# A change to a kernel

A Trainium2 kernel in Tile. Each change is traced through the code before it is run; then its result is given, and at the end why.

## The inputs

From the reference program:

~~~python
D_MODEL = 1024
BATCH = 1
SEQ = 256
DEPTH = 1
A_HEADS = 8
A_HEAD_DIM = 64
A_WIDTH = A_HEADS * A_HEAD_DIM
MOBA_BLOCK = 256
MOBA_TOPK = 3
MOBA_Q_CHUNK = 32
B_HEADS = 8
B_NOPE = 64
B_ROPE = 32
B_V = 64
B_WIDTH = B_HEADS * B_V
Q_LORA = 256
KV_LORA = 128
MLA_Q_BLOCK = 128
PEER_HEADS = 8
PEER_NKEYS = 128
PEER_EXPERTS = PEER_NKEYS * PEER_NKEYS
PEER_HALF = 128
PEER_QDIM = 2 * PEER_HALF
PEER_TOPK = 16
PEER_TOKEN_CHUNK = 128
ROPE_THETA = 10000.0
RMS_EPS = 1e-6
IN_WIDTHS = (A_WIDTH, A_WIDTH, A_WIDTH, Q_LORA, KV_LORA, B_ROPE, D_MODEL, D_MODEL)
IN_TOTAL = 3 * A_WIDTH + Q_LORA + KV_LORA + B_ROPE + 2 * D_MODEL
kernel_name = "hybrid_moba_mla_peer_block"
_drawn_inputs = setup_inputs
def setup_inputs(seed: int = 0) -> dict:
    key = jax.random.key(seed)
    ks = jax.random.split(key, 20)
    f32 = jnp.float32
    L = DEPTH
    def nrm(k, shape, scale):
        return jax.random.normal(k, shape, f32) * scale
    def gain(k, shape):
        return 1.0 + 0.02 * jax.random.normal(k, shape, f32)
    x = jax.random.normal(ks[0], (BATCH, SEQ, D_MODEL), f32)
    positions = jnp.broadcast_to(jnp.arange(SEQ, dtype=jnp.int32), (BATCH, SEQ))
    return {
        "x": x,
        "positions": positions,
        "mix_norm_g": gain(ks[1], (L, D_MODEL)),
        "w_in": nrm(ks[2], (L, D_MODEL, IN_TOTAL), D_MODEL ** -0.5),
        "q_norm_g": gain(ks[3], (L, Q_LORA)),
        "w_q_up": nrm(ks[4], (L, Q_LORA, B_HEADS * (B_NOPE + B_ROPE)), Q_LORA ** -0.5),
        "kv_norm_g": gain(ks[5], (L, KV_LORA)),
        "w_kv_up": nrm(ks[6], (L, KV_LORA, B_HEADS * (B_NOPE + B_V)), KV_LORA ** -0.5),
        "w_branch_a": nrm(ks[7], (L, A_WIDTH, D_MODEL), A_WIDTH ** -0.5),
        "w_branch_b": nrm(ks[8], (L, B_WIDTH, D_MODEL), B_WIDTH ** -0.5),
        "w_out": nrm(ks[9], (L, D_MODEL, D_MODEL), D_MODEL ** -0.5),
        "ffn_norm_g": gain(ks[10], (L, D_MODEL)),
        "w_peer_query": nrm(ks[11], (L, D_MODEL, PEER_HEADS * PEER_QDIM), D_MODEL ** -0.5),
        "peer_sub_keys_1": nrm(ks[12], (L, PEER_HEADS, PEER_NKEYS, PEER_HALF), PEER_HALF ** -0.5),
        "peer_sub_keys_2": nrm(ks[13], (L, PEER_HEADS, PEER_NKEYS, PEER_HALF), PEER_HALF ** -0.5),
        "peer_expert_u": nrm(ks[14], (L, PEER_EXPERTS, D_MODEL), D_MODEL ** -0.5),
        "peer_expert_v": nrm(ks[15], (L, PEER_EXPERTS, D_MODEL), (PEER_HEADS * PEER_TOPK) ** -0.5),
        "final_norm_g": gain(ks[16], (D_MODEL,)),
    }
def setup_inputs(seed=0):
    import zlib
    import numpy as np
    out = dict(_drawn_inputs(seed))
    spreads = {}
    factors = {'mix_norm_g': 8.0,
     'q_norm_g': 8.0,
     'kv_norm_g': 8.0,
     'ffn_norm_g': 45.906,
     'final_norm_g': 8.203}
    for name, (base, spread) in spreads.items():
        noise = np.random.default_rng([zlib.crc32(name.encode()), seed]).standard_normal(out[name].shape)
        drawn = base * np.exp(spread * noise) if base else spread * noise
        out[name] = __import__('jax').numpy.asarray(drawn.astype(out[name].dtype))
    for name, factor in factors.items():
        out[name] = (out[name] * factor).astype(out[name].dtype)
    return out
~~~

## The kernel

This version passes the check below. Parts that the changes do not touch are left out, as marked.

~~~python
import math
from contextlib import ExitStack
import ml_dtypes
import numpy as np
import concourse.bass as bass
import concourse.tile as tile
from concourse import mybir
from concourse._compat import with_exitstack
F32 = mybir.dt.float32
F32R = mybir.dt.float32r
BF = mybir.dt.bfloat16
U32 = mybir.dt.uint32
I32 = mybir.dt.int32
AF = mybir.ActivationFunctionType
OP = mybir.AluOpType
AX = mybir.AxisListType
P = 128
T = 256
NT = 2
D = 1024
ND = 8
H = 8
EPS = 1e-6
NEG = -1.0e30
NA = 7
NCAND = 16 + 8 * NA + 8
CHUNKS = (416, 512, 512, 512, 512, 512, 512, 512)
SCALE_A = 1.0 / math.sqrt(64)
SCALE_B = 1.0 / math.sqrt(96)
NLA = 14
NLA1 = 7
C_ID, C_FREQ, C_W = 0, 128, 176
B_ID, B_MASK, B_I16, B_IOTA, B_W = 0, 128, 384, 640, 1664
@with_exitstack
def block_kernel(ctx, tc, consts, constb, pos, x, g_mix, g_ffn, g_fin, w_in, g_q, w_qup, g_kv, w_kvup,
                 w_ba, w_bb, w_out, w_pq, keys, exp_u, exp_v, out):
    nc = tc.nc
    V, S, G, PE = nc.vector, nc.scalar, nc.gpsimd, nc.tensor
    ctx.enter_context(tc.manual_schedule())
    per = ctx.enter_context(tc.tile_pool(name="per", bufs=1))
    wp = ctx.enter_context(tc.tile_pool(name="wp", bufs=4))
    ps = ctx.enter_context(tc.tile_pool(name="ps", bufs=1, space=bass.MemoryType.PSUM))
    dram = ctx.enter_context(tc.tile_pool(name="dram", bufs=1, space=bass.MemoryType.DRAM))
    def acc():
        return ps.tile([P, 512], F32, name="acc", tag="acc", bufs=4)
    def sct():
        return ps.tile([P, 512], F32, name="sc", tag="sc", bufs=2)
    def trt():
        return ps.tile([P, 512], F32, name="tr", tag="tr", bufs=2)
    units = []
    def add(ap, w):
        units.append((ap, w))
        return len(units) - 1
    def flat_units(t, off, n, w):
        return [add(t[:, off + u * w: off + (u + 1) * w], w) for u in range(n)]
    def chunk_units(c):
        return flat_units(w_in, sum(CHUNKS[:c]) * 8, 4, 2 * CHUNKS[c])
    U_C = {c: chunk_units(c) for c in range(3)}
    U_QUP = flat_units(w_qup, 0, 2, 768)
    U_KVUP = flat_units(w_kvup, 0, 1, 1024)
    for c in range(3, 8):
        U_C[c] = chunk_units(c)
    U_BA = [flat_units(w_ba, 2048 * hf, 2, 1024) for hf in range(2)]
    U_BB = [flat_units(w_bb, 2048 * hf, 2, 1024) for hf in range(2)]
    U_OUT = {}
# ... lines 66 to 70 left out
    U_Q, U_U, U_V = {}, {}, {}
    def add_q(h):
        for c in range(2 * h, 2 * h + 2):
            units.append((w_pq[c * P:(c + 1) * P, :], 1024))
            U_Q[c] = len(units) - 1
    def add_u(j):
        units.append((exp_u[j], 1024))
        U_U[j] = len(units) - 1
    for h in range(H):
        add_q(h)
    for j in range(NLA):
        add_u(j)
    for j in range(P):
        if j + NLA < P:
            add_u(j + NLA)
        units.append((exp_v[:, j, :], 1024))
        U_V[j] = len(units) - 1
    lo_eng = {i: True for c in range(4, 8) for i in U_C[c]}
    lo_eng.update({i: True for hf in range(2) for i in U_BA[hf]})
    lo_eng.update({U_Q[i]: True for i in range(16)})
    lo_eng.update({U_U[j]: True for j in range(NLA + 1)})
    raw, split = {}, {}
    state = {"dma": 0, "split": 0, "end": len(units), "cap": U_V[0]}
    def emit_dma():
        i = state["dma"]
        if i >= state["end"]:
            return
        ap, w = units[i]
        raw[i] = wp.tile([P, 1024], F32, name="raw")
        nc.sync.dma_start(raw[i][:, :w], ap)
        state["dma"] += 1
    def emit_split():
        i = state["split"]
        if i >= state["end"]:
            return
        while state["dma"] <= min(i + 3, state["cap"] - 1):
            emit_dma()
        ap, w = units[i]
        r = raw.pop(i)
        hi = wp.tile([P, 1024], F32R, name="hi")
        lo = wp.tile([P, 1024], F32R, name="lo")
        S.activation(hi[:, :w], r[:, :w], AF.Copy)
        e = G if lo_eng.get(i) else V
        e.tensor_tensor(lo[:, :w], r[:, :w], hi[:, :w].bitcast(F32), op=OP.subtract)
        split[i] = (hi, lo)
        state["split"] += 1
    def wget(i, ahead=2):
        while state["split"] <= min(i + ahead, state["cap"] - 1):
            emit_split()
        return split.pop(i)
    def mm3(o, sh, sl, mh, ml, start, stop):
        PE.matmul(o, sh, mh, start=start, stop=False)
        PE.matmul(o, sh, ml, start=False, stop=False)
        PE.matmul(o, sl, mh, start=False, stop=stop)
    cst = per.tile([P, C_W], F32, name="cst")
    ident = cst[:, C_ID:C_ID + P]
    cb = per.tile([P, B_W], BF, name="cb")
    identb = cb[:, B_ID:B_ID + P]
    maskb = cb[:, B_MASK:B_MASK + 2 * P]
    i16b = cb[:, B_I16:B_I16 + 256].rearrange("p (a k) -> p a k", a=16)
    iota8 = cb[:, B_IOTA:B_IOTA + 1024].rearrange("p (n t) -> p n t", t=8)
    small = per.tile([P, 64], F32, name="small")
    nc.gpsimd.memset(small[:, 63:64], -0.5)
    h2h = per.tile([P, ND, T], F32R, name="h2h")
    h2l = per.tile([P, ND, T], F32R, name="h2l")
    ijT = per.tile([P, 2, T], BF, name="ijT")
    gT = per.tile([P, T], F32, name="gT")
    x2d = dram.tile([T, D], F32, name="x2d")
    p1 = ExitStack()
    pb = p1.enter_context(tc.tile_pool(name="pb", bufs=1))
    def n4(name):
        return pb.tile([P, 1024], F32, name=name, tag="n4", bufs=8)
    def t8(name):
        return pb.tile([P, 8, T], F32R, name=name, tag="t8", bufs=4)
    xt = [n4("x0"), n4("x1")]
    gb = n4("gb")
    for hf in range(2):
        cs = slice(hf * 512, (hf + 1) * 512)
        nc.sync.dma_start(xt[0][:, cs], x[0:P, cs])
        nc.sync.dma_start(gb[:, cs], g_mix[:, cs].to_broadcast([P, 512]))
    nc.scalar.dma_start(cst, consts)
    emit_dma()
    nc.sync.dma_start(xt[1], x[P:2 * P, :])
    for _ in range(3):
        emit_dma()
    posi = pb.tile([P, NT], I32, name="posi")
    nc.gpsimd.dma_start(posi, pos)
    gqb = pb.tile([P, 384], F32, name="gqb")
    nc.gpsimd.dma_start(gqb[:, :256], g_q.to_broadcast([P, 256]))
    nc.gpsimd.dma_start(gqb[:, 256:], g_kv.to_broadcast([P, 128]))
    nc.gpsimd.dma_start(cb, constb)
    def rsqrt_mean(ss, n):
        G.tensor_scalar(ss, ss, 1.0 / n, EPS, op0=OP.mult, op1=OP.add)
        G.tensor_tensor(ss, ss, small[:, 63:64], op=OP.pow)
    def quad_T(src, dh, dl, t, b0, nb=4, scale=None, ps_=trt):
        tr = ps_()
        for b in range(nb):
            PE.transpose(tr[:, b * P:(b + 1) * P], src[:, b * P:(b + 1) * P], ident)
        tv = tr[:, :nb * P].rearrange("p (b n) -> p b n", b=nb)
        dst = (slice(None), slice(b0, b0 + nb), slice(t * P, (t + 1) * P))
        if scale is None:
            S.activation(dh[dst], tv, AF.Copy)
            V.tensor_tensor(dl[dst], tv, dh[dst].bitcast(F32), op=OP.subtract)
        else:
            S.activation(dh[dst], tv, AF.Copy, scale=scale)
            V.scalar_tensor_tensor(dl[dst], tv, scale, dh[dst].bitcast(F32), op0=OP.mult, op1=OP.subtract)
    hTh, hTl = t8("hTh"), t8("hTl")
    xg = [n4("xg") for _ in range(NT)]
    def gain_mul(t):
        for hf in range(2):
            cs = slice(hf * 512, (hf + 1) * 512)
            V.tensor_tensor(xg[t][:, cs], xt[t][:, cs], gb[:, cs], op=OP.mult)
    def gain_T(t):
        if t == 1:
            gain_mul(1)
        for hf in range(2):
            quad_T(xg[t][:, hf * 512:(hf + 1) * 512], hTh, hTl, t, 4 * hf)
        if t == 1:
            emit_split()
    gain_mul(0)
    rs1 = [small[:, t:t + 1] for t in range(NT)]
    def row_scales():
        for t in range(NT):
            junk = n4("junk")
            S.activation(junk, xt[t], AF.Square, accum_out=rs1[t])
            rsqrt_mean(rs1[t], D)
    def step(ids, u, nd, w, th, tl, tiles, before=None):
        hi, lo = wget(ids[u], 0 if before else 2)
        n = 2 if nd > 1 else 1
        for t in range(NT):
            if before:
                before(t)
            sl = slice(t * P, (t + 1) * P)
            for k in range(n):
                db = n * u + k
                mm3(tiles[t][:, :w], th[:, db, sl], tl[:, db, sl],
                    hi[:, k * w:(k + 1) * w], lo[:, k * w:(k + 1) * w], db == 0, db == nd - 1)
    def chunk(c, between=()):
        tiles = [acc(), acc()]
        for u in range(4):
            step(U_C[c], u, ND, CHUNKS[c], hTh, hTl, tiles, before=gain_T if c == u == 0 else None)
            if u < len(between):
                between[u]()
        return tiles
    def rope(dst, src, cs, sn, nh, half):
        tc_ = pb.tile([P, 512], F32, name="rc", tag="rc", bufs=2)
        ts_ = pb.tile([P, 512], F32, name="rs", tag="rs", bufs=2)
        w = nh * 2 * half
        sh = [P, nh, 2, half]
        s4 = src.rearrange("p h (z f) -> p h z f", z=2)
        V.tensor_tensor(tc_[:, :w].rearrange("p (h z f) -> p h z f", h=nh, z=2), s4,
                        cs[:, None, None, :].to_broadcast(sh), op=OP.mult)
        V.tensor_tensor(ts_[:, :w].rearrange("p (h z f) -> p h z f", h=nh, z=2), s4,
                        sn[:, None, None, :].to_broadcast(sh), op=OP.mult)
        c3 = tc_[:, :w].rearrange("p (h z) -> p h z", h=nh)
        s3 = ts_[:, :w].rearrange("p (h z) -> p h z", h=nh)
        G.tensor_tensor(dst[:, :, :half], c3[:, :, :half], s3[:, :, half:], op=OP.subtract)
        G.tensor_tensor(dst[:, :, half:], c3[:, :, half:], s3[:, :, :half], op=OP.add)
    posf = pb.tile([P, NT], F32, name="posf")
    V.tensor_copy(posf, posi)
    ang = pb.tile([P, NT, 48], F32, name="ang")
    kk = pb.tile([P, NT, 48], F32, name="kk")
    arg = pb.tile([P, 2, NT, 48], F32, name="arg")
    trig = pb.tile([P, 2, NT, 48], F32, name="trig")
    trs = pb.tile([P, 2, NT, 32], F32, name="trs")
    def angles():
        for t in range(NT):
            V.tensor_scalar(ang[:, t], cst[:, C_FREQ:C_FREQ + 48], posf[:, t:t + 1], None, op0=OP.mult)
        MAGIC = 1.5 * 2.0 ** 23
        C1 = 6.28125
        C2 = float(np.float32(np.round((2 * math.pi - C1) * 2 ** 20) / 2 ** 20))
        C3 = 2 * math.pi - C1 - C2
        for w in range(2):
# ... lines 244 to 253 left out
    def sines():
        S.activation(trig, arg, AF.Sin)
        for t in range(NT):
            V.tensor_scalar(trs[:, :, t], trig[:, :, t, :32], rs1[t], None, op0=OP.mult)
    lat = chunk(0, (lambda: None, row_scales, angles))
    sines()
    cTh = pb.tile([P, 3, T], F32R, name="cTh")
    cTl = pb.tile([P, 3, T], F32R, name="cTl")
    kpe = pb.tile([P, NT, 32], F32, name="kpe")
    cn = [n4("cn"), n4("cn")]
    def latent_sums(t):
        c = cn[t]
        S.activation(c[:, :416], lat[t][:, :416], AF.Copy, scale=rs1[t])
        for k, (a, b) in enumerate(((0, 256), (256, 384))):
            ss = small[:, 4 + 2 * t + k:5 + 2 * t + k]
            S.activation(c[:, 512 + a:512 + b], c[:, a:b], AF.Square, accum_out=ss)
            rsqrt_mean(ss, b - a)
    def latent_norm(t):
        c = cn[t]
        for k, (a, b) in enumerate(((0, 256), (256, 384))):
            ss = small[:, 4 + 2 * t + k:5 + 2 * t + k]
            V.scalar_tensor_tensor(c[:, 512 + a:512 + b], c[:, a:b], ss, gqb[:, a:b], op0=OP.mult, op1=OP.mult)
        rope(kpe[:, t:t + 1, :], c[:, None, 384:416], trig[:, 0, t, 32:48], trig[:, 1, t, 32:48], 1, 16)
# ... lines 277 to 279 left out
    qaT = pb.tile([P, 4, T], F32, name="qaT", tag="t4", bufs=4)
    kaT = pb.tile([P, 4, T], F32, name="kaT", tag="t4", bufs=4)
    def qa_evac(tiles, which):
        for t in range(NT):
            rope(qk_n[t][:, which * 512:(which + 1) * 512].rearrange("p (h z) -> p h z", h=H),
                 tiles[t].rearrange("p (h z) -> p h z", h=H), trs[:, 0, t], trs[:, 1, t], H, 32)
    def qa_T(which, dst):
        for t in range(NT):
            tr = trt()
            for b in range(4):
                PE.transpose(tr[:, b * P:(b + 1) * P],
                             qk_n[t][:, which * 512 + b * P:which * 512 + (b + 1) * P], ident)
            S.activation(dst[:, :, t * P:(t + 1) * P], tr.rearrange("p (b n) -> p b n", b=4), AF.Copy)
# ... lines 293 to 301 left out
    vb = [pb.tile([P, 512], F32, name="vb", tag="v", bufs=4) for _ in range(NT)]
    va = [pb.tile([P, 512], F32, name="va", tag="v", bufs=4) for _ in range(NT)]
    for hf in range(2):
        tiles = [acc(), acc()]
        hi, lo = wget(U_QUP[hf])
# ... lines 307 to 316 left out
    hi, lo = wget(U_KVUP[0])
# ... lines 318 to 332 left out
        S.activation(va[t], vps[t], AF.Copy, scale=rs1[t])
    qbT = t8("qbT")
    kbT = t8("kbT")
    def mla_T(src, dst, t, hf):
        tr = acc()
        for b in range(4):
            h = 4 * hf + b
            PE.transpose(tr[:96, b * P:(b + 1) * P], src[t][:, h * 96:(h + 1) * 96], ident)
        V.tensor_copy(dst.bitcast(F32)[:96, 4 * hf:4 * hf + 4, t * P:(t + 1) * P],
                      tr[:96].rearrange("p (b n) -> p b n", b=4))
    mla_steps = [(s, d, t, hf) for s, d in ((qb_n, qbT), (kb_n, kbT)) for t in range(NT) for hf in range(2)]
    ya = pb.tile([P, NT, 512], F32, name="ya", tag="y", bufs=2)
    yb = pb.tile([P, NT, 512], F32, name="yb", tag="y", bufs=2)
# ... lines 346 to 351 left out
    live = {}
    def att_a(i):
# ... lines 354 to 358 left out
        st = pb.tile([P, 8], F32, name="st", tag="st", bufs=4)
# ... lines 360 to 362 left out
        p = pb.tile([P, 384], F32, name="p", tag="p", bufs=2)
        S.activation(p[:, :128], s[:, 256:384], AF.Exp, bias=st[:, 2:3], scale=sc, accum_out=st[:, 4:5])
        S.activation(p[:, 128:], s[:, :256], AF.Exp, bias=st[:, 3:4], scale=sc, accum_out=st[:, 5:6])
        live[i] = (p, st)
    def att_b(i):
        p, st = live[i]
        tr = trt()
        for b in range(3):
            PE.transpose(tr[:, b * P:(b + 1) * P], p[:, b * P:(b + 1) * P], ident)
        pt = pb.tile([P, 384], F32, name="pt", tag="pt", bufs=2)
        V.tensor_copy(pt, tr[:, :384])
        live[i] = (pt, st, tr)
    def att_c(i):
        q, k, v, h, sc, y = heads[i]
        pt, st, tr = live.pop(i)
        hs = slice(h * 64, (h + 1) * 64)
        PE.matmul(tr[:, 384:448], pt[:, :128], v[0][:, hs], start=True, stop=True)
        PE.matmul(tr[:, 448:512], pt[:, 128:256], v[0][:, hs], start=True, stop=False)
        PE.matmul(tr[:, 448:512], pt[:, 256:384], v[1][:, hs], start=False, stop=True)
        V.reciprocal(st[:, 6:8], st[:, 4:6])
        V.tensor_tensor(y[:, :, hs], tr[:, 384:512].rearrange("p (t z) -> p t z", t=2),
                        st[:, 6:8, None].to_broadcast([P, 2, 64]), op=OP.mult)
    tg = [[pb.tile([P, 1024], F32, name=f"tg{g}{t}") for t in range(NT)] for g in range(2)]
# ... lines 386 to 388 left out
    def y_T(y, g, t):
        if t == 0:
            yT[g] = [pb.tile([P, 4, T], F32R, name=f"yT{g}{k}", tag="t4", bufs=4) for k in range(2)]
        quad_T(y[:, t], yT[g][0], yT[g][1], t, 0, ps_=acc)
    def gate_gen(c):
        tiles = [acc(), acc()]
        for u in range(4):
            step(U_C[4 + c], u, ND, 512, hTh, hTl, tiles)
            if u == 3:
                for t in range(NT):
                    S.activation(tg[c // 2][t][:, (c % 2) * 512:(c % 2 + 1) * 512], tiles[t], AF.Tanh,
                                 scale=rsh[:, t:t + 1])
            yield
    def branch_gen(g, hf):
        tiles = [acc(), acc()]
        cs = slice(hf * 512, (hf + 1) * 512)
        for u in range(2):
            step((U_BA, U_BB)[g][hf], u, 4, 512, yT[g][0], yT[g][1], tiles)
            if u == 1:
                for t in range(NT):
                    V.scalar_tensor_tensor(tg[g][t][:, cs], tg[g][t][:, cs], 1.0, tiles[t], op0=OP.add, op1=OP.mult)
                    if g == 1:
                        V.tensor_tensor(tg[1][t][:, cs], tg[1][t][:, cs], tg[0][t][:, cs], op=OP.add)
            yield
    def fillers():
        for c in range(4):
            yield from gate_gen(c)
        for hf in range(2):
            yield from branch_gen(0, hf)
    fill = fillers()
    def filler():
        next(fill, None)
    NHD = 2 * H
# ... lines 422 to 439 left out
    def merge_T(hf):
        for t in range(NT):
            quad_T(tg[1][t][:, hf * 512:(hf + 1) * 512], mTh, mTl, t, 4 * hf, scale=0.5)
    for _ in branch_gen(1, 0):
        pass
# ... lines 445 to 447 left out
    for _ in bb1:
        pass
    gb = n4("gb2")
    nc.gpsimd.dma_start(gb, g_ffn.to_broadcast([P, D]))
    wo = [[acc(), acc()], [acc(), acc()]]
    for hf in range(2):
        for u in range(2):
# ... lines 455 to 460 left out
    def residual(t, hf):
        cs = slice(hf * 512, (hf + 1) * 512)
        V.tensor_tensor(x2[t][:, cs], wo[hf][t], xt[t][:, cs], op=OP.add)
        S.activation(hg[t][:, cs], x2[t][:, cs], AF.Square, accum_out=ss2[:, 2 * hf + t:2 * hf + t + 1])
        ss = ss2[:, t:t + 1]
        if hf == 0:
            G.tensor_scalar(ss, ss, 1.0 / D, EPS, op0=OP.mult, op1=OP.add)
        else:
            V.scalar_tensor_tensor(ss, ss2[:, 2 + t:3 + t], 1.0 / D, ss, op0=OP.mult, op1=OP.add)
            G.tensor_tensor(ss, ss, small[:, 63:64], op=OP.pow)
    def h2_scale(t):
        for hf in range(2):
            cs = slice(hf * 512, (hf + 1) * 512)
            V.scalar_tensor_tensor(hg[t][:, cs], x2[t][:, cs], ss2[:, t:t + 1], gb[:, cs], op0=OP.mult, op1=OP.mult)
    wl = {(hf, u): wget(U_OUT[hf, 2 + u], 0) for hf in range(2) for u in range(2)}
    for t in range(NT):
        sl = slice(t * P, (t + 1) * P)
        for hf in range(2):
            for k in range(4):
                hi, lo = wl[hf, k // 2]
                cs = slice((k % 2) * 512, (k % 2 + 1) * 512)
                mm3(wo[hf][t], mTh[:, 4 + k, sl], mTl[:, 4 + k, sl], hi[:, cs], lo[:, cs], False, k == 3)
            residual(t, hf)
            if (t, hf) == (0, 1):
                emit_split()
            if (t, hf) == (1, 0):
                h2_scale(0)
# ... lines 488 to 492 left out
    for t in range(NT):
        nc.sync.dma_start(x2d[t * P:(t + 1) * P, :], x2[t])
    p1.close()
    mp = ctx.enter_context(tc.tile_pool(name="mp", bufs=1))
    gm = mp.tile([P, P, T], F32, name="gm")
    at = [0]
    def temp(cols):
        a = at[0]
        n = -(-cols // T)
        at[0] = a + n
        return gm[:, P - a - n:P - a, :].rearrange("p a b -> p (a b)")[:, :cols]
    HG = H // 2
    BT = [(t, g) for t in range(NT) for g in range(2)]
    def chk(ap):
        return ap.rearrange("p (c h k) -> p c h k", c=2, h=HG)
    kt = temp(2 * H * P).rearrange("p (c n) -> p c n", n=P)
    nc.sync.dma_start(kt, keys)
    mval = {b: chk(temp(P)) for b in BT}
    midx = {b: chk(temp(P).bitcast(U32)) for b in BT}
    cand = {b: temp(HG * NCAND).rearrange("p (h c) -> p h c", h=HG) for b in BT}
    bpos = {b: temp(HG * 16).bitcast(U32).rearrange("p (h k) -> p h k", h=HG) for b in BT}
    best = [temp(P).rearrange("p (h k) -> p h k", h=H) for _ in range(NT)]
    dec = {b: temp(6 * 64).rearrange("p (c k) -> p c k", c=6) for b in BT}
    oh = temp(1024).bitcast(BF).rearrange("p (h a k) -> p h a k", h=H, a=16)
    ix = {b: temp(P).bitcast(BF).rearrange("p (h z) -> p h z", z=2) for b in BT}
    ab = temp(64).bitcast(BF).rearrange("p (c h k) -> p c h k", c=2, h=HG)
    rep = [temp(P) for _ in range(2)]
    sel = [temp(3 * P).rearrange("p (c k) -> p c k", c=3) for _ in range(NT)]
    def gelu_pool(name):
        return mp.tile([P, T], F32, name=name, tag="s1", bufs=8)
    def u_mm(j):
        hi, lo = wget(U_U[j])
        s = sct()
        so = s[:, :T]
        for b in range(ND):
            bs = slice(b * P, (b + 1) * P)
            PE.matmul(so, hi[:, bs], h2h[:, b, :], start=b == 0, stop=False)
            PE.matmul(so, hi[:, bs], h2l[:, b, :], start=False, stop=False)
            PE.matmul(so, lo[:, bs], h2h[:, b, :], start=False, stop=b == ND - 1)
        return so
    def la_block(j):
        so = u_mm(j)
        S.activation(gm[:, j, :], so, AF.Gelu)
    qs = {}
    def query(n):
        hi, lo = wget(U_Q[n])
        q = sct()
        for b in range(ND):
            bs = slice(b * P, (b + 1) * P)
            PE.matmul(q[:, :T], hi[:, bs], h2h[:, b, :], start=b == 0, stop=False)
            PE.matmul(q[:, :T], hi[:, bs], h2l[:, b, :], start=False, stop=False)
            PE.matmul(q[:, :T], lo[:, bs], h2h[:, b, :], start=False, stop=b == ND - 1)
        qs[n] = mp.tile([P, T], F32, name="qt", tag="s1", bufs=8)
        S.activation(qs[n], q[:, :T], AF.Copy)
    def scores(n):
        s = acc()[:, :T].rearrange("p (t n) -> p t n", t=NT)
        qt = qs.pop(n)
        for t in range(NT):
            PE.matmul(s[:, t, :], qt[:, t * P:(t + 1) * P], kt[:, n, :], start=True, stop=True)
        g, r = divmod(n // 2, HG)
        top16([(mval[t, g][:, n % 2, r, :], midx[t, g][:, n % 2, r, :], s[:, t, :], rep[t]) for t in range(NT)])
    def top16(jobs):
        n = range(len(jobs))
        for val, idx, src, r in jobs:
            V.max(val[:, 0:8], src)
        for val, idx, src, r in jobs:
            V.match_replace(r, val[:, 0:8], src, -3.0e38)
        for val, idx, src, r in jobs:
            V.max_index(idx[:, 0:8], val[:, 0:8], src)
        for val, idx, src, r in jobs:
            V.max(val[:, 8:16], r)
        for val, idx, src, r in jobs:
            V.max_index(idx[:, 8:16], val[:, 8:16], r)
    def candidates(b):
        m, c = mval[b], cand[b]
        E = V if b[1] else G
        E.tensor_tensor(c[:, :, 0:16], m[:, 0, :, 0:1].to_broadcast([P, HG, 16]), m[:, 1], op=OP.add)
        E.tensor_tensor(c[:, :, 16:16 + 8 * NA].rearrange("p h (a b) -> p h a b", a=NA),
                        m[:, 0, :, 1:1 + NA, None].to_broadcast([P, HG, NA, 8]),
                        m[:, 1, :, None, 0:8].to_broadcast([P, HG, NA, 8]), op=OP.add)
        E.tensor_tensor(c[:, :, 16 + 8 * NA:], m[:, 0, :, 1 + NA:16],
                        m[:, 1, :, 0:1].to_broadcast([P, HG, 8]), op=OP.add)
        S.activation(ix[b], midx[b].rearrange("p c h k -> p (c h k)")[:, :, None].to_broadcast([P, P, 2]), AF.Copy)
    def retrieve_top(b):
        t, g = b
        c, pos = cand[b], bpos[b]
        bs = best[t][:, g * HG:(g + 1) * HG]
        for h in range(0, HG, 2):
            top16([(bs[:, h + k, :], pos[:, h + k, :], c[:, h + k, :], rep[k][:, :NCAND]) for k in range(2)])
        kc = slice(g * 64, (g + 1) * 64)
        V.tensor_tensor(sel[t][:, 2, kc].rearrange("p (h k) -> p h k", h=HG), bs,
                        bs[:, :, 0:1].to_broadcast([P, HG, 16]), op=OP.subtract)
    def retrieve_idx(b):
        t, g = b
        pos, d = bpos[b], dec[b]
        pf = pos.rearrange("p h k -> p (h k)")
        kc = slice(g * 64, (g + 1) * 64)
        V.tensor_scalar(d[:, 0].bitcast(U32), pf, 3, None, op0=OP.logical_shift_right)
        V.tensor_scalar(d[:, 1].bitcast(U32), pf, 7, None, op0=OP.bitwise_and)
        V.tensor_copy(d[:, 4], pf)
        V.tensor_copy(d[:, 3], d[:, 0].bitcast(U32))
        V.tensor_copy(d[:, 5], d[:, 1].bitcast(U32))
        V.tensor_scalar(d[:, 0], d[:, 3], 1.0, 8.0, op0=OP.is_equal, op1=OP.mult)
        V.scalar_tensor_tensor(d[:, 5], d[:, 4], 15.5 + 8 * NA, d[:, 5], op0=OP.is_lt, op1=OP.mult)
        V.tensor_scalar(d[:, 3], d[:, 3], -1.0, 0.0, op0=OP.add, op1=OP.max)
        V.tensor_tensor(ab[:, 1].rearrange("p h k -> p (h k)"), d[:, 5], d[:, 0], op=OP.add)
        V.scalar_tensor_tensor(ab[:, 0].rearrange("p h k -> p (h k)"), d[:, 4], -float(8 + 8 * NA), d[:, 3],
                               op0=OP.add, op1=OP.max)
        abv = ab.rearrange("p c h k -> p (c h) k")
        V.tensor_tensor(oh, abv[:, :, None, :].to_broadcast([P, H, 16, 16]),
                        i16b[:, None, :, :].to_broadcast([P, H, 16, 16]), op=OP.is_equal)
        o2 = oh.rearrange("p h a (k z) -> p (h a) k z", z=2)
        V.tensor_tensor(o2, o2, ix[b][:, :, None, :].to_broadcast([P, P, 8, 2]), op=OP.mult)
        n = 8
        while n > 1:
            V.tensor_tensor(oh[:, :, :n], oh[:, :, :n], oh[:, :, n:2 * n], op=OP.add)
            n //= 2
        o4 = oh.rearrange("p (c h) a k -> p c h a k", c=2)
        V.tensor_tensor(sel[t][:, 0:2, kc].rearrange("p c (h k) -> p c h k", h=HG),
                        o4[:, :, :, 0], o4[:, :, :, 1], op=OP.add)
    def index_T(t):
        tr = trt()
        for k in range(2):
            PE.transpose(tr[:, k * P:(k + 1) * P], sel[t][:, k], ident)
        S.activation(ijT[:, :, t * P:(t + 1) * P], tr[:, :2 * P].rearrange("p (k n) -> p k n", k=2), AF.Copy)
    def gate_exp(t):
        S.activation(sel[t][:, 2], sel[t][:, 2], AF.Exp)
    def gate_sums(t):
        e = sel[t][:, 2].rearrange("p (h k) -> p h k", h=H)
        sm = small[:, 16 + 8 * t:24 + 8 * t]
        V.tensor_reduce(sm, e, AX.X, OP.add)
        V.reciprocal(sm, sm)
        V.tensor_tensor(e, e, sm[:, :, None].to_broadcast([P, H, 16]), op=OP.mult)
    def gate_T(t):
        tr = trt()
        PE.transpose(tr[:, :P], sel[t][:, 2], ident)
        S.activation(gT[:, t * P:(t + 1) * P], tr[:, :P], AF.Copy)
    la = [0]
    def more_la(n):
        for _ in range(n):
            if la[0] < NLA:
                la_block(la[0])
                la[0] += 1
    for n in range(2 * H):
        query(n)
        if n:
            scores(n - 1)
        if n == H + 2:
            for t in range(NT):
                candidates((t, 0))
        if n in (H + 3, H + 6):
            retrieve_top(((n - H) // 6, 0))
            retrieve_idx(((n - H) // 6, 0))
    more_la(1)
    scores(2 * H - 1)
    more_la(NLA1 - 1)
    candidates((0, 1))
    candidates((1, 1))
    retrieve_top((0, 1))
    retrieve_idx((0, 1))
    retrieve_top((1, 1))
    more_la(NLA - 2 - la[0])
    index_T(0)
    while state["split"] < state["cap"]:
        emit_split()
    for t in range(NT):
        gate_exp(t)
    more_la(1)
    for t in range(NT):
        gate_sums(t)
    NB = 8
    NG = T // NB
    ohb, ohf, gps = {}, {}, {}
    def onehot(q):
        if q >= NG:
            return
        ts_ = slice(q * NB, (q + 1) * NB)
        o = wp.tile([P, 2, P, NB], BF, name="ob", tag="hi")
        V.tensor_tensor(o, ijT[:, :, None, ts_].to_broadcast([P, 2, P, NB]),
                        iota8[:, None].to_broadcast([P, 2, P, NB]), op=OP.is_equal)
        oi = wp.tile([P, NB, P], F32, name="oi", tag="raw")
        S.activation(oi, o[:, 0].rearrange("p n t -> p t n"), AF.Copy)
        ohb[q] = o, oi
    def weigh(q):
        if q >= NG:
            return
        ts_ = slice(q * NB, (q + 1) * NB)
        o, oi = ohb.pop(q)
        oj = wp.tile([P, NB, P], F32, name="oj", tag="lo")
        (V if q % 3 == 2 else G).tensor_tensor(oj, o[:, 1].rearrange("p n t -> p t n"),
                                               gT[:, ts_, None].to_broadcast([P, NB, P]), op=OP.mult)
        ohf[q] = oi, oj
    def scatter(q):
        oi, oj = ohf.pop(q)
        for half in range(2):
            g = acc().rearrange("p (t n) -> p t n", t=4)
            for k in range(4):
                PE.matmul(g[:, k, :], oi[:, 4 * half + k, :], oj[:, 4 * half + k, :], start=True, stop=True)
            gps[q, half] = g
    def place(q):
        if q < 0:
            return
        for half in range(2):
            t0 = q * NB + 4 * half
            gv = gps.pop((q, half)).rearrange("p t n -> p n t")
            V.tensor_tensor(gm[:, :NLA, t0:t0 + 4], gm[:, :NLA, t0:t0 + 4], gv[:, :NLA, :], op=OP.mult)
            S.activation(gm[:, NLA:, t0:t0 + 4], gv[:, NLA:, :], AF.Copy)
    onehot(0)
    more_la(NLA)
    for t in range(NT):
        gate_T(t)
    onehot(1)
    weigh(0)
    retrieve_idx((1, 1))
    for q in range(NG):
        if q == 1:
            index_T(1)
        onehot(q + 2)
        weigh(q + 1)
        scatter(q)
        place(q - 1)
    place(NG - 1)
    state["cap"] = len(units)
    av = {}
    def u_step(j):
        so = u_mm(j)
        gl = gelu_pool("gl")
        S.activation(gl, so, AF.Gelu)
        V.tensor_tensor(gm[:, j, :], gm[:, j, :], gl, op=OP.mult)
    def a_split(j):
        ah = mp.tile([P, T], F32R, name="ah", tag="s1", bufs=8)
        al = mp.tile([P, T], F32R, name="al", tag="s1", bufs=8)
        S.activation(ah, gm[:, j, :], AF.Copy)
        V.tensor_tensor(al, gm[:, j, :], ah.bitcast(F32), op=OP.subtract)
        av[j] = (ah, al)
    yo = [[acc(), acc()], [acc(), acc()]]
    def v_mm(j, t, halves=(0, 1)):
        hi, lo, ah, al = vv[j]
        sl = slice(t * P, (t + 1) * P)
        for w in range(2):
            for hf in halves:
                cs = slice(hf * 512, (hf + 1) * 512)
                PE.matmul(yo[t][hf], ah[:, sl], (hi, lo)[w][:, cs], start=j == 0 and w == 0, stop=False)
        for hf in halves:
            cs = slice(hf * 512, (hf + 1) * 512)
            PE.matmul(yo[t][hf], al[:, sl], hi[:, cs], start=False, stop=j == P - 1)
    vv = {}
    LAST = 3
    for j in range(P):
        if j + NLA < P:
            u_step(j + NLA)
        if j == 0:
            a_split(0)
        if j + 1 < P:
            a_split(j + 1)
        vv[j] = (*wget(U_V[j]), *av.pop(j))
        if j < P - LAST:
            for t in range(NT):
                v_mm(j, t)
            del vv[j]
    xr = [wp.tile([P, 1024], F32, name="xr", tag="raw") for _ in range(NT)]
    gf = wp.tile([P, 1024], F32, name="gf", tag="raw")
    for t in range(NT):
        nc.sync.dma_start(xr[t], x2d[t * P:(t + 1) * P, :])
    nc.sync.dma_start(gf, g_fin.to_broadcast([P, D]))
    xo = wp.tile([P, 1024], F32, name="xo", tag="raw")
    ssf = small[:, 40:44]
    def closing(t, hf):
        cs = slice(hf * 512, (hf + 1) * 512)
        V.tensor_tensor(xr[t][:, cs], xr[t][:, cs], yo[t][hf], op=OP.add)
        S.activation(xo[:, cs], xr[t][:, cs], AF.Square, accum_out=ssf[:, 2 * hf + t:2 * hf + t + 1])
        ss = ssf[:, t:t + 1]
        if hf == 0:
            G.tensor_scalar(ss, ss, 1.0 / D, EPS, op0=OP.mult, op1=OP.add)
        else:
            V.scalar_tensor_tensor(ss, ssf[:, 2 + t:3 + t], 1.0 / D, ss, op0=OP.mult, op1=OP.add)
            G.tensor_tensor(ss, ss, small[:, 63:64], op=OP.pow)
    def finish(t):
        for hf in range(2):
            cs = slice(hf * 512, (hf + 1) * 512)
            V.scalar_tensor_tensor(xr[t][:, cs], xr[t][:, cs], ssf[:, t:t + 1], gf[:, cs], op0=OP.mult, op1=OP.mult)
            nc.sync.dma_start(out[t * P:(t + 1) * P, cs], xr[t][:, cs])
    for j in range(P - LAST, P):
        v_mm(j, 0)
# ... lines 777 to 784 left out
    finish(1)
_OUTS = [((T, D), 'float32')]
def _constants():
    c = np.zeros((P, C_W), np.float32)
    c[:, C_ID:C_ID + P] = np.eye(P)
    for o, dim in ((0, 64), (32, 32)):
        f = np.float32(10000.0) ** (-np.arange(0, dim, 2, dtype=np.float32) / np.float32(dim))
        c[:, C_FREQ + o:C_FREQ + o + dim // 2] = f.astype(np.float32)
    b = np.zeros((P, B_W), np.float32)
    b[:, B_ID:B_ID + P] = np.eye(P)
    b[:, B_MASK:B_MASK + 2 * P] = np.where(np.arange(2 * P)[None, :] % P <= np.arange(P)[:, None], 0.0, NEG)
    b[:, B_I16:B_I16 + 256] = np.repeat(np.arange(16), 16)
    b[:, B_IOTA:B_IOTA + 1024] = np.repeat(np.arange(P), 8)
    return c, b.astype(ml_dtypes.bfloat16)
def _layout(x, positions, mix_norm_g, w_in, q_norm_g, w_q_up, kv_norm_g, w_kv_up, w_branch_a, w_branch_b,
            w_out, ffn_norm_g, w_peer_query, peer_sub_keys_1, peer_sub_keys_2, peer_expert_u,
            peer_expert_v, final_norm_g):
    def halves(a, nd, n):
        a = np.asarray(a)[0].reshape(nd, P, 2, n)
        return a.transpose(1, 2, 0, 3).reshape(P, 2 * nd * n)
    c32, c16 = _constants()
    w = np.asarray(w_in)[0]
    edges = {0: 1536, 1: 0, 2: 512, 3: 1024, 4: 1952, 5: 2464, 6: 2976, 7: 3488}
    wi = np.concatenate([w[:, edges[c]:edges[c] + n].reshape(8, P, n).transpose(1, 0, 2).reshape(P, 8 * n)
                         for c, n in enumerate(CHUNKS)], axis=1)
    wq = np.asarray(w_peer_query)[0].reshape(8, P, 16, P).transpose(2, 1, 0, 3).reshape(16 * P, 1024)
    k1, k2 = np.asarray(peer_sub_keys_1)[0], np.asarray(peer_sub_keys_2)[0]
    kt = np.stack([k1, k2], axis=1).transpose(3, 0, 1, 2).reshape(P, 16, P)
    u = np.asarray(peer_expert_u)[0].reshape(P, P, 8, P).transpose(1, 3, 2, 0).reshape(P, P, 1024)
    v = np.asarray(peer_expert_v)[0].reshape(P, P, 1024)
    return {
        "consts": c32,
        "constb": c16,
        "pos": np.asarray(positions).reshape(NT, P).T,
        "x": np.asarray(x)[0],
        "g_mix": np.asarray(mix_norm_g),
        "g_ffn": np.asarray(ffn_norm_g),
        "g_fin": np.asarray(final_norm_g)[None],
        "w_in": wi,
        "g_q": np.asarray(q_norm_g),
        "w_qup": halves(w_q_up, 2, 384),
        "g_kv": np.asarray(kv_norm_g),
        "w_kvup": np.asarray(w_kv_up)[0],
        "w_ba": halves(w_branch_a, 4, 512),
        "w_bb": halves(w_branch_b, 4, 512),
        "w_out": halves(w_out, 8, 512),
        "w_pq": wq,
        "keys": kt,
        "exp_u": u,
        "exp_v": v,
    }
def kernel(**inputs):
# ... lines 837 to 842 left out
    for name, a in _layout(**inputs).items():
        a = np.ascontiguousarray(a)
        arrays[f"in_{name}_dram"] = a
        args.append(nc.dram_tensor(f"in_{name}_dram", a.shape, _mybir.dt.from_np(a.dtype), kind="ExternalInput").ap())
    for i, (shape, dtype) in enumerate(_OUTS):
        dt = _mybir.dt.from_np(np.dtype(dtype))
        args.append(nc.dram_tensor(f"out_{i}_dram", shape, dt, kind="ExternalOutput").ap())
    with _tile.TileContext(nc) as tc:
        block_kernel(tc, *args)
    r = _run(nc, [arrays], core_ids=[0])
    return r.results[0]["out_0_dram"].reshape(1, T, D)
~~~

## The check

Each version is built for the chip and then run in the instruction-level simulator with its race detector on. The run must end, and the outputs must be finite and agree with the reference within bounds. A version can fail by a data race, a semaphore race, a deadlock, NaN or inf, wrong values, a read of memory that it has not written, or a refusal by the build. The simulator fills memory that was never written with NaN and refuses most reads of bytes that still belong to an earlier tile. Tile gives a tile its slot at its first write; tiles of one tag take their slots in the order in which the code first writes them, while other ready work may be reordered; a deadlock over slots is found when the kernel is built. The race detector takes semaphore waits and drains, with what follows from them, as order. Queue order serves between TensorE's matmuls and transposes, except in the row-tile case below; on another engine it does not order a compute instruction's write after an earlier compute instruction's read, whatever the distance. It also counts as data races, when nothing orders them, two engines on one PSUM bank and 32-partition quadrant, reads included; two matmuls from different row tiles of one tiling mode into one bank and quadrant; and two Pool instructions in which different Q7 cores both read or both write the same 16 partitions, the cores being counted from each operand's start partition. A wait on an engine's compute instruction covers its earlier compute instructions. Most reads of SBUF or PSUM bytes last written under another tensor's name are refused, padding included.

## Change 1, to the kernel above

~~~diff
--- before.py
+++ after.py
@@ -27,10 +27,12 @@
 CHUNKS = (416, 512, 512, 512, 512, 512, 512, 512)
 SCALE_A = 1.0 / math.sqrt(64)
 SCALE_B = 1.0 / math.sqrt(96)
-NLA = 14
-NLA1 = 7
+NLA1 = 30
+NB = 4
+NG = T // NB
+NLA = NLA1 + NG // 2
 C_ID, C_FREQ, C_W = 0, 128, 176
-B_ID, B_MASK, B_I16, B_IOTA, B_W = 0, 128, 384, 640, 1664
+B_ID, B_MASK, B_I16, B_IOTA, B_W = 0, 128, 384, 640, 640 + 128 * NB
 @with_exitstack
 def block_kernel(ctx, tc, consts, constb, pos, x, g_mix, g_ffn, g_fin, w_in, g_q, w_qup, g_kv, w_kvup,
                  w_ba, w_bb, w_out, w_pq, keys, exp_u, exp_v, out):
@@ -38,7 +40,7 @@
     V, S, G, PE = nc.vector, nc.scalar, nc.gpsimd, nc.tensor
     ctx.enter_context(tc.manual_schedule())
     per = ctx.enter_context(tc.tile_pool(name="per", bufs=1))
-    wp = ctx.enter_context(tc.tile_pool(name="wp", bufs=4))
+    wp = ctx.enter_context(tc.tile_pool(name="wp", bufs=1))
     ps = ctx.enter_context(tc.tile_pool(name="ps", bufs=1, space=bass.MemoryType.PSUM))
     dram = ctx.enter_context(tc.tile_pool(name="dram", bufs=1, space=bass.MemoryType.DRAM))
     def acc():
@@ -88,34 +90,34 @@
     lo_eng = {i: True for c in range(4, 8) for i in U_C[c]}
     lo_eng.update({i: True for hf in range(2) for i in U_BA[hf]})
     lo_eng.update({U_Q[i]: True for i in range(16)})
-    lo_eng.update({U_U[j]: True for j in range(NLA + 1)})
+    lo_eng.update({U_U[j]: True for j in range(NLA1 - 2)})
     raw, split = {}, {}
-    state = {"dma": 0, "split": 0, "end": len(units), "cap": U_V[0]}
+    state = {"dma": 0, "split": 0, "end": len(units)}
     def emit_dma():
         i = state["dma"]
         if i >= state["end"]:
             return
         ap, w = units[i]
-        raw[i] = wp.tile([P, 1024], F32, name="raw")
+        raw[i] = wp.tile([P, 1024], F32, name="raw", tag="raw", bufs=6)
         nc.sync.dma_start(raw[i][:, :w], ap)
         state["dma"] += 1
     def emit_split():
         i = state["split"]
         if i >= state["end"]:
             return
-        while state["dma"] <= min(i + 3, state["cap"] - 1):
+        while state["dma"] <= min(i + 3, state["end"] - 1):
             emit_dma()
         ap, w = units[i]
         r = raw.pop(i)
-        hi = wp.tile([P, 1024], F32R, name="hi")
-        lo = wp.tile([P, 1024], F32R, name="lo")
+        hi = wp.tile([P, 1024], F32R, name="hi", tag="hi", bufs=4)
+        lo = r.bitcast(F32R)
         S.activation(hi[:, :w], r[:, :w], AF.Copy)
         e = G if lo_eng.get(i) else V
         e.tensor_tensor(lo[:, :w], r[:, :w], hi[:, :w].bitcast(F32), op=OP.subtract)
         split[i] = (hi, lo)
         state["split"] += 1
     def wget(i, ahead=2):
-        while state["split"] <= min(i + ahead, state["cap"] - 1):
+        while state["split"] <= min(i + ahead, state["end"] - 1):
             emit_split()
         return split.pop(i)
     def mm3(o, sh, sl, mh, ml, start, stop):
@@ -128,7 +130,7 @@
     identb = cb[:, B_ID:B_ID + P]
     maskb = cb[:, B_MASK:B_MASK + 2 * P]
     i16b = cb[:, B_I16:B_I16 + 256].rearrange("p (a k) -> p a k", a=16)
-    iota8 = cb[:, B_IOTA:B_IOTA + 1024].rearrange("p (n t) -> p n t", t=8)
+    iota = cb[:, B_IOTA:B_IOTA + 128 * NB].rearrange("p (n t) -> p n t", t=NB)
     small = per.tile([P, 64], F32, name="small")
     nc.gpsimd.memset(small[:, 63:64], -0.5)
     h2h = per.tile([P, ND, T], F32R, name="h2h")
@@ -136,6 +138,7 @@
     ijT = per.tile([P, 2, T], BF, name="ijT")
     gT = per.tile([P, T], F32, name="gT")
     x2d = dram.tile([T, D], F32, name="x2d")
+    gld = dram.tile([NLA, P, T], F32, name="gld")
     p1 = ExitStack()
     pb = p1.enter_context(tc.tile_pool(name="pb", bufs=1))
     def n4(name):
@@ -519,7 +522,7 @@
     rep = [temp(P) for _ in range(2)]
     sel = [temp(3 * P).rearrange("p (c k) -> p c k", c=3) for _ in range(NT)]
     def gelu_pool(name):
-        return mp.tile([P, T], F32, name=name, tag="s1", bufs=8)
+        return mp.tile([P, T], F32, name=name, tag="gl", bufs=3)
     def u_mm(j):
         hi, lo = wget(U_U[j])
         s = sct()
@@ -532,7 +535,9 @@
         return so
     def la_block(j):
         so = u_mm(j)
-        S.activation(gm[:, j, :], so, AF.Gelu)
+        gl = gelu_pool("gl")
+        S.activation(gl, so, AF.Gelu)
+        nc.gpsimd.dma_start(gld[j], gl)
     qs = {}
     def query(n):
         hi, lo = wget(U_Q[n])
@@ -542,7 +547,7 @@
             PE.matmul(q[:, :T], hi[:, bs], h2h[:, b, :], start=b == 0, stop=False)
             PE.matmul(q[:, :T], hi[:, bs], h2l[:, b, :], start=False, stop=False)
             PE.matmul(q[:, :T], lo[:, bs], h2h[:, b, :], start=False, stop=b == ND - 1)
-        qs[n] = mp.tile([P, T], F32, name="qt", tag="s1", bufs=8)
+        qs[n] = mp.tile([P, T], F32, name="qt", tag="s1", bufs=5)
         S.activation(qs[n], q[:, :T], AF.Copy)
     def scores(n):
         s = acc()[:, :T].rearrange("p (t n) -> p t n", t=NT)
@@ -645,83 +650,82 @@
             retrieve_idx(((n - H) // 6, 0))
     more_la(1)
     scores(2 * H - 1)
-    more_la(NLA1 - 1)
     candidates((0, 1))
     candidates((1, 1))
-    retrieve_top((0, 1))
-    retrieve_idx((0, 1))
-    retrieve_top((1, 1))
-    more_la(NLA - 2 - la[0])
-    index_T(0)
-    while state["split"] < state["cap"]:
-        emit_split()
+    for t in range(NT):
+        retrieve_top((t, 1))
+        retrieve_idx((t, 1))
+    more_la(NLA1 - 3 - la[0])
     for t in range(NT):
         gate_exp(t)
+        gate_sums(t)
+    for t in range(NT):
+        index_T(t)
     more_la(1)
     for t in range(NT):
-        gate_sums(t)
-    NB = 8
-    NG = T // NB
+        gate_T(t)
     ohb, ohf, gps = {}, {}, {}
     def onehot(q):
         if q >= NG:
             return
         ts_ = slice(q * NB, (q + 1) * NB)
-        o = wp.tile([P, 2, P, NB], BF, name="ob", tag="hi")
-        V.tensor_tensor(o, ijT[:, :, None, ts_].to_broadcast([P, 2, P, NB]),
-                        iota8[:, None].to_broadcast([P, 2, P, NB]), op=OP.is_equal)
-        oi = wp.tile([P, NB, P], F32, name="oi", tag="raw")
-        S.activation(oi, o[:, 0].rearrange("p n t -> p t n"), AF.Copy)
-        ohb[q] = o, oi
+        o = mp.tile([P, P, NB], BF, name="ob", tag="ob", bufs=2)
+        V.tensor_tensor(o, ijT[:, 0, None, ts_].to_broadcast([P, P, NB]), iota, op=OP.is_equal)
+        oj = mp.tile([P, NB, P], F32, name="oj", tag="oj", bufs=2)
+        V.tensor_tensor(oj, ijT[:, 1, ts_, None].to_broadcast([P, NB, P]),
+                        iota[:, None, :, 0].to_broadcast([P, NB, P]), op=OP.is_equal)
+        ohb[q] = o, oj
     def weigh(q):
         if q >= NG:
             return
-        ts_ = slice(q * NB, (q + 1) * NB)
-        o, oi = ohb.pop(q)
-        oj = wp.tile([P, NB, P], F32, name="oj", tag="lo")
-        (V if q % 3 == 2 else G).tensor_tensor(oj, o[:, 1].rearrange("p n t -> p t n"),
-                                               gT[:, ts_, None].to_broadcast([P, NB, P]), op=OP.mult)
+        o, oj = ohb.pop(q)
+        oi = mp.tile([P, NB, P], F32, name="oi", tag="oi", bufs=2)
+        for k in range(NB):
+            S.activation(oi[:, k, :], o[:, :, k], AF.Copy, scale=gT[:, q * NB + k:q * NB + k + 1])
         ohf[q] = oi, oj
     def scatter(q):
         oi, oj = ohf.pop(q)
-        for half in range(2):
-            g = acc().rearrange("p (t n) -> p t n", t=4)
-            for k in range(4):
-                PE.matmul(g[:, k, :], oi[:, 4 * half + k, :], oj[:, 4 * half + k, :], start=True, stop=True)
-            gps[q, half] = g
+        g = acc().rearrange("p (t n) -> p t n", t=NB)
+        for k in range(NB):
+            PE.matmul(g[:, k, :], oi[:, k, :], oj[:, k, :], start=True, stop=True)
+        gps[q] = g
     def place(q):
         if q < 0:
             return
-        for half in range(2):
-            t0 = q * NB + 4 * half
-            gv = gps.pop((q, half)).rearrange("p t n -> p n t")
-            V.tensor_tensor(gm[:, :NLA, t0:t0 + 4], gm[:, :NLA, t0:t0 + 4], gv[:, :NLA, :], op=OP.mult)
-            S.activation(gm[:, NLA:, t0:t0 + 4], gv[:, NLA:, :], AF.Copy)
+        gv = gps.pop(q).rearrange("p t n -> p n t")
+        dst = gm[:, :, q * NB:(q + 1) * NB]
+        if q % 3 == 2:
+            S.activation(dst, gv, AF.Copy)
+        else:
+            V.tensor_copy(dst, gv)
     onehot(0)
-    more_la(NLA)
-    for t in range(NT):
-        gate_T(t)
+    more_la(1)
     onehot(1)
     weigh(0)
-    retrieve_idx((1, 1))
+    more_la(1)
     for q in range(NG):
-        if q == 1:
-            index_T(1)
+        scatter(q)
         onehot(q + 2)
+        if q % 2:
+            more_la(1)
         weigh(q + 1)
-        scatter(q)
         place(q - 1)
     place(NG - 1)
-    state["cap"] = len(units)
-    av = {}
+    av, rl = {}, {}
     def u_step(j):
         so = u_mm(j)
         gl = gelu_pool("gl")
         S.activation(gl, so, AF.Gelu)
         V.tensor_tensor(gm[:, j, :], gm[:, j, :], gl, op=OP.mult)
+    def reload(j):
+        if j < NLA:
+            rl[j] = mp.tile([P, T], F32, name="rl", tag="gl", bufs=3)
+            nc.sync.dma_start(rl[j], gld[j])
     def a_split(j):
-        ah = mp.tile([P, T], F32R, name="ah", tag="s1", bufs=8)
-        al = mp.tile([P, T], F32R, name="al", tag="s1", bufs=8)
+        if j < NLA:
+            V.tensor_tensor(gm[:, j, :], gm[:, j, :], rl.pop(j), op=OP.mult)
+        ah = mp.tile([P, T], F32R, name="ah", tag="s1", bufs=5)
+        al = mp.tile([P, T], F32R, name="al", tag="s1", bufs=5)
         S.activation(ah, gm[:, j, :], AF.Copy)
         V.tensor_tensor(al, gm[:, j, :], ah.bitcast(F32), op=OP.subtract)
         av[j] = (ah, al)
@@ -738,24 +742,29 @@
             PE.matmul(yo[t][hf], al[:, sl], hi[:, cs], start=False, stop=j == P - 1)
     vv = {}
     LAST = 3
+    reload(0)
+    reload(1)
     for j in range(P):
+        if j == 0:
+            a_split(0)
         if j + NLA < P:
             u_step(j + NLA)
-        if j == 0:
-            a_split(0)
         if j + 1 < P:
             a_split(j + 1)
+        reload(j + 2)
         vv[j] = (*wget(U_V[j]), *av.pop(j))
         if j < P - LAST:
             for t in range(NT):
                 v_mm(j, t)
             del vv[j]
-    xr = [wp.tile([P, 1024], F32, name="xr", tag="raw") for _ in range(NT)]
-    gf = wp.tile([P, 1024], F32, name="gf", tag="raw")
+    def spent(k):
+        return gm[:, 4 * k:4 * k + 4, :].rearrange("p a b -> p (a b)")
+    xr = [spent(t) for t in range(NT)]
+    gf = spent(2)
     for t in range(NT):
         nc.sync.dma_start(xr[t], x2d[t * P:(t + 1) * P, :])
     nc.sync.dma_start(gf, g_fin.to_broadcast([P, D]))
-    xo = wp.tile([P, 1024], F32, name="xo", tag="raw")
+    xo = spent(3)
     ssf = small[:, 40:44]
     def closing(t, hf):
         cs = slice(hf * 512, (hf + 1) * 512)
@@ -794,7 +803,7 @@
     b[:, B_ID:B_ID + P] = np.eye(P)
     b[:, B_MASK:B_MASK + 2 * P] = np.where(np.arange(2 * P)[None, :] % P <= np.arange(P)[:, None], 0.0, NEG)
     b[:, B_I16:B_I16 + 256] = np.repeat(np.arange(16), 16)
-    b[:, B_IOTA:B_IOTA + 1024] = np.repeat(np.arange(P), 8)
+    b[:, B_IOTA:B_IOTA + 128 * NB] = np.repeat(np.arange(P), NB)
     return c, b.astype(ml_dtypes.bfloat16)
 def _layout(x, positions, mix_norm_g, w_in, q_norm_g, w_q_up, kv_norm_g, w_kv_up, w_branch_a, w_branch_b,
             w_out, ffn_norm_g, w_peer_query, peer_sub_keys_1, peer_sub_keys_2, peer_expert_u,
~~~

### Trace

1. Hunks in order.
   - Constants: `NLA1 = 30`, `NB = 4`, `NG = 64`, `NLA = 62`, and the iota table has 128*NB columns.
   - `wp` gets `bufs=1` with explicit tags, `raw` 6 and `hi` 4. The tag `lo` goes, because `lo = r.bitcast(F32R)`.
   - "cap" becomes "end". `lo_eng` covers U_U[0..27].
   - New DRAM tile `gld`. `gelu_pool` moves to tag `gl` with 3 bufs. `la_block` stores to `gld`.
   - Tag `s1` goes from 8 to 5 bufs (`qt`, `ah`, `al`).
   - The retrieval tail is reordered. The one-hot work uses `mp` tags `ob`, `oj`, `oi`. `place` overwrites all of `gm`.
   - `reload` brings gelu values back, and `a_split` multiplies them in.
   - The closing buffers `xr`, `gf`, `xo` become views of `gm`.

2. Does every early gelu block get computed exactly once? The first `more_la(1)` gives 1. `more_la(NLA1 - 3 - la[0])` adds 26, giving 27. Then 28, 29 and 30 follow. The loop has 32 odd q, so it ends at 62 = NLA. The main loop runs `u_step(j + 62)` for j = 0..65, covering 62..127. All 128 are covered, and the unit order uses the same NLA.

3. SBUF space in the second phase, in bytes per partition.
   - `per`: 704 + 2304 + 256 + 8192 + 8192 + 1024 + 1024 = 21696.
   - `wp`: 10 * 4096 = 40960.
   - `mp`: 131072 + gl 3072 + s1 5120 + ob 2048 + oj 4096 + oi 4096 = 149504.
   - The sum is 212160. The Trainium skill's SBUF page gives about 208 KiB usable, so about 700 bytes remain. The fit is narrow.

4. Are `raw` slots enough with `lo` in place? On `wget(i)` units up to i+2 are split and DMAs reach i+5, so i..i+5 are six live tiles. The slot wanted by i+5 is that of i-1, whose matmuls are already issued.
   The `wl` place is tighter: four units are held (i-3..i) and DMAs reach i+3, seven tiles. The DMA of i+3 waits for `wl`'s first unit, last read in the t = 1 matmuls. Those matmuls need `mTh`, `mTl`, `wl` and `wo`, none of which depends on that DMA or on the fifth `hi` from `emit_split()` at (0,1). The wait resolves.

5. Is the in-place subtract sound? `e.tensor_tensor(lo, r, hi, subtract)` reads and writes the same addresses element by element, after the Scalar read of `r`. The name is one tile seen through a bitcast, and the write is made as F32R before the matmul reads it.

6. One-hot shapes. `ijT[:, 0, None, ts_]` is [P,1,4], broadcast against `iota` [P,128,4]. `ijT[:, 1, ts_, None]` is [P,4,1] against `iota[:, None, :, 0]` [P,1,128], whose values are n. `oi[:, k, :]` is the first one-hot scaled by a [P,1] fp32 column of `gT`. The product over slots is the same gate matrix, with the weight on the other factor. `gT` is written for both t by `gate_T` before `weigh(0)`.

7. Does `place` destroy temporaries still needed? The temps take 53 rows at the top of `gm`, rows 75..127. `index_T`, `gate_exp`, `gate_sums` and `gate_T` for both t, and all `retrieve_idx` calls, now precede the first `place`. They are views of the same tile, so the write is ordered behind those reads. Each `place` reads one `acc` bank with one engine, chosen by q % 3.

8. Tag `gl`, three slots. rl0 and rl1 are written, `a_split(0)` consumes rl0, and gl62 takes the third slot. `a_split(1)` then frees rl1, and `reload(2)` takes rl0's slot. At j = 1 gl63 and `reload(3)` take the slots of rl1 and gl62. Every release precedes its claimant in the code. `rl` reads `gld[j]`, written by `la_block`, so the DRAM bytes exist.

9. Tag `s1`, five slots. In the query loop two `qt` tiles are live at most. In the main loop at j = 0, `ah0`, `al0`, `ah1`, `al1` are live, four tiles. At j = 60, `a_split(61)` takes the fifth slot and one that `v_mm(59, ·)` has released; those matmuls are already issued. This closes for every trip with `j < P - LAST`.

10. What happens in the last trips, where `LAST = 3`? `if j < P - LAST` skips `v_mm` for j = 125, 126, 127, and `vv[j]` keeps their `ah` and `al`.
    - At j = 124 `a_split(125)` makes two tiles.
    - At j = 125 `a_split(126)` makes two more, taking released slots of 124 and earlier.
    - At j = 126 `a_split(127)` needs two more. That is six tiles held against `bufs=5`.
    `ah127` gets the fifth slot. `al127`, written by Vector, must wait until one of ah125, al125, ah126, al126 or ah127 is released.

11. Who releases ah125? `v_mm(j, t)` reads `ah[:, sl]` and `al[:, sl]` for one t. After the loop comes `for j in range(P - LAST, P): v_mm(j, 0)`, and the t = 1 calls come after it in the left-out lines 777 to 784. So each of the four older tiles has its last reader there.
    On TensorE the order written is v_mm(125,0), v_mm(126,0), v_mm(127,0), then v_mm(125,1). `v_mm(127, 0)` ends with `PE.matmul(yo[t][hf], al[:, sl], hi[:, cs], ...)`, which reads al127. The Trainium skill's TensorE page says matmuls start and complete in program order.
    So al127 waits for v_mm(125,1), which stands behind v_mm(127,0), which waits for al127. That is a cycle. With 8 slots the six tiles fitted.

12. Can reordering break it? The kernel enters `tc.manual_schedule()`, so the written order is expected to hold. Only hoisting a t = 1 matmul pair of j = 125 past v_mm(127,0) would free a slot.

13. Remaining place: `xr`, `gf`, `xo` use rows 0..15 of `gm`, long consumed by `a_split`. They are written by DMA or Square before being read. `hi` at the end holds three of four slots and `raw` three of six, with no further loads.

14. Weighing: the arithmetic and the other slot tags close, and space fits by about 700 bytes. The `s1` tag is short by one tile at the end, a cycle found while slots are assigned. The forecast is a deadlock over `s1` at the build, the only remaining doubt being reordering of the t = 1 matmuls.

Verdict before the run: it deadlocks (chance of passing: 10 in 100).

### Result

The version deadlocked.

~~~text
DeadlockException: Deadlock detected!
Tile al_10697 (needed by I-10699, InstTensorTensor from kernel.py::730) is waiting for a slot of tag 's1' of pool 'mp' (bufs=5); all of that tag's slots are held by ah_10670, ah_10689, ah_10696, al_10671, al_10690.
If the tiles on a line above must be live at the same time, raise bufs= for their tag or give some of them another tag.
  line 859, in kernel: with _tile.TileContext(nc) as tc:
~~~

## Trying a fix

Steps 10 and 11 found it: al_10697 is al127, and ah_10670, al_10671, ah_10689, al_10690 and ah_10696 are ah125 to ah127 in `s1`. A sixth `s1` slot costs 1024 bytes, above step 3's margin of about 700, whereas `gl` is idle after j = 65.

~~~diff
--- before.py
+++ after.py
@@ -726,5 +726,5 @@
             V.tensor_tensor(gm[:, j, :], gm[:, j, :], rl.pop(j), op=OP.mult)
         ah = mp.tile([P, T], F32R, name="ah", tag="s1", bufs=5)
-        al = mp.tile([P, T], F32R, name="al", tag="s1", bufs=5)
+        al = mp.tile([P, T], F32R, name="al", tag="s1" if j < P - 1 else "gl", bufs=5 if j < P - 1 else 3)
         S.activation(ah, gm[:, j, :], AF.Copy)
         V.tensor_tensor(al, gm[:, j, :], ah.bitcast(F32), op=OP.subtract)
~~~

Five tiles then fit the five `s1` slots at the end, and al127 takes a `gl` slot whose last readers, `rl61` and `gl125` to `gl127`, are issued by j = 65. Tile sizes match, so no space is added and the left-out lines keep `LAST = 3`. The build had already placed everything before al127. What remains is the unrun part: a race or wrong value that the deadlock hid, for instance in the `gm` views at the close. Chance of passing: 85 in 100.

The patched version was refused by the build.

~~~text
DOES NOT COMPILE: [INTERNAL_ERROR] [NCC_INLA001] Unhandled exception with message: === BIR verification failed ===
Reason: Instruction output is consumed by FP32r matmult I-137 but is not rounded to FP32r
Instruction: I-90
Opcode: DMACopy
Instruction Source: (DMACopy: I-90)Source Kernel "kernel:"File "kernel.py",line 102
Output index: 0
Argument AP:
Access Pattern: [[1024,128],[1,832]]
Offset: 0
Memory Location: {raw_89}@SB<0,38208>(128x4096)#Internal DebugInfo: <raw_89||[128, 1024]>
[cut]
~~~

### A second try, on top of the first

The first fault is gone: the deadlock no longer shows, and one that it hid does. The message, cut at the end, says that DMACopy I-90 writes raw_89 without rounding to FP32r, though matmul I-137 reads it so. [1,832] is 2 * 416, a unit of `U_C[0]`. The line set off by change 1 is `lo = r.bitcast(F32R)`: one 128x4096 location now has an unrounded DMA as a writer, and the later subtract does not excuse it. Every unit has this. `lo` needs its own tile. Four are needed, as `wl` holds four units. The same ten `wp` slots become `raw` 2, `hi` 4, `lo` 4, as two more would add 8192 bytes against step 3's margin of about 700. Two `raw` slots need a lookahead of one.

~~~diff
--- before.py
+++ after.py
@@ -99,5 +99,5 @@
             return
         ap, w = units[i]
-        raw[i] = wp.tile([P, 1024], F32, name="raw", tag="raw", bufs=6)
+        raw[i] = wp.tile([P, 1024], F32, name="raw", tag="raw", bufs=2)
         nc.sync.dma_start(raw[i][:, :w], ap)
         state["dma"] += 1
@@ -106,10 +106,10 @@
         if i >= state["end"]:
             return
-        while state["dma"] <= min(i + 3, state["end"] - 1):
+        while state["dma"] <= min(i + 1, state["end"] - 1):
             emit_dma()
         ap, w = units[i]
         r = raw.pop(i)
         hi = wp.tile([P, 1024], F32R, name="hi", tag="hi", bufs=4)
-        lo = r.bitcast(F32R)
+        lo = wp.tile([P, 1024], F32R, name="lo", tag="lo", bufs=4)
         S.activation(hi[:, :w], r[:, :w], AF.Copy)
         e = G if lo_eng.get(i) else V
@@ -155,6 +155,5 @@
     emit_dma()
     nc.sync.dma_start(xt[1], x[P:2 * P, :])
-    for _ in range(3):
-        emit_dma()
+    emit_dma()
     posi = pb.tile([P, NT], I32, name="posi")
     nc.gpsimd.dma_start(posi, pos)
~~~

Only Scalar then writes `hi` and only Vector or Pool writes `lo`, both as F32R. Ten slots of 4096 bytes keep the space total. Each `lo` slot frees with the matmuls of its unit, as its `hi` does. For its slot the DMA of unit i+1 waits only for the split of i-1, earlier in the code. The risk is left-out lines that load further ahead, and a race or wrong value not yet run. Chance of passing: 84 in 100.

The patched version passed the check.

The pass confirms both repairs together. The patched version was not run on a chip. It cures both faults. It gives up the in-place `lo` and the deeper loading of `raw`. No run had two `raw` slots with the longer lookahead, so "need a lookahead of one" is unproven. "rl61" holds no `gl` slot last, since `gl123` to `gl127` come later; how the left-out lines use `LAST` is not printed.

## Why change 1 failed

The rule for the first fault is printed in its message: tiles that must be live together need as many slots of their tag. Three deferred trips hold 3 × 2 tiles. The passing kernel's `bufs=8` for `s1` covered them.

The second rule is in the build's refusal: a DMA that loads a kernel input into a tile that an FP32r matmul reads has to round to FP32r. The check goes by the named location, here `raw_89`, and not by the slot: al127 passed in tag `gl`, whose `gl` tiles an activation writes as F32. So a bitcast in front of the matmul does not separate the loaded values from the later difference. Before the change `raw` was an F32 tile that no matmul read. `hi` and `lo` were F32R tiles, each written only by a compute instruction.

On a chip. The build stops while the instructions are being ordered, so no program exists and nothing reaches a chip.

The trace in hindsight. The forecast was right about the first run, and by the real cause. Steps 10 and 11 decided it: six tiles against five slots, then the order of `v_mm(j, 0)` ahead of every t = 1 read of those trips.

The sums recount: 62 blocks, 212160 bytes, 53 temporary rows. Step 5 is false for the build. It counts the F32R write as enough, but the build refuses the unrounded DMA into the same tile. The deadlock hid this, so step 14 was wrong to leave only reordering in doubt. Step 12 is false in a detail: the pair of j = 126 that reads al126 would free a slot as well, if hoisted.

Step 11 rested partly on the left-out lines for the t = 1 calls; the deadlock bears out that they stand behind al127's first reader. The pass of the patched version supports the rest as patched, but not the six `raw` slots of step 4, which it no longer has.

To carry over. When a change lowers `bufs` for a shared tag, count the live tiles in the last trips too, where a deferred tail such as `LAST = 3` holds more tiles than the steady loop, and see whether the first tail reader of the newest tile stands before the last readers of the older ones. When a tile is read as an FP32r matmul operand, check every writer of that tile, the load included.
